# A change to a kernel

A Trainium2 kernel in Tile for eight cores. Each change is traced through the code before it is run; then its result is given, and at the end why.

## The inputs

From the reference program:

~~~python
D_MODEL = 2048
BATCH = 1
SEQ = 512
DEPTH = 1
DEC_BATCH = 1
DEC_SEQ = 1024
PAST_LEN = 128
HEAD_DIM = 64
N_HEADS_A = 16
N_KV_HEADS_A = 4
GROUP_A = N_HEADS_A // N_KV_HEADS_A
WINDOW = 128
BLOCK = 128
N_HEADS_B = 8
D_A = N_HEADS_A * HEAD_DIM
D_KV_A = N_KV_HEADS_A * HEAD_DIM
D_B = N_HEADS_B * 2 * HEAD_DIM
D_MIX = D_A + D_B
SPLIT_WIDTHS = [D_A, D_KV_A, D_KV_A, D_A, D_B, D_B, D_B, D_B]
D_IN_PROJ = sum(SPLIT_WIDTHS)
SPLIT_POINTS = [int(c) for c in np.cumsum(SPLIT_WIDTHS)[:-1]]
NUM_BUCKETS = 32
MAX_DISTANCE = 128
EPS = 1e-6
kernel_name = "hymba_swa_sink_diffattn_t5bias_encoder"
_drawn_inputs = setup_float32
def setup_float32(seed: int = 0) -> dict:
    key = jax.random.key(0)
    ks = jax.random.split(key, 13)
    f32 = jnp.float32
    return {
        "x_prompt": jax.random.normal(ks[0], (BATCH, SEQ, D_MODEL), f32),
        "x_sample": jax.random.normal(ks[1], (DEC_BATCH, DEC_SEQ, D_MODEL), f32),
        "norm_g": 1.0 + 0.05 * jax.random.normal(ks[2], (DEPTH, D_MODEL), f32),
        "w_in": jax.random.normal(ks[3], (DEPTH, D_MODEL, D_IN_PROJ), f32) * D_MODEL ** -0.5,
        "w_out": jax.random.normal(ks[4], (DEPTH, D_MIX, D_MODEL), f32) * D_MIX ** -0.5,
        "sink": 0.5 * jax.random.normal(ks[5], (DEPTH, N_HEADS_A), f32),
        "lambda_q1": 0.1 * jax.random.normal(ks[6], (DEPTH, HEAD_DIM), f32),
        "lambda_k1": 0.1 * jax.random.normal(ks[7], (DEPTH, HEAD_DIM), f32),
        "lambda_q2": 0.1 * jax.random.normal(ks[8], (DEPTH, HEAD_DIM), f32),
        "lambda_k2": 0.1 * jax.random.normal(ks[9], (DEPTH, HEAD_DIM), f32),
        "subln_g": 1.0 + 0.05 * jax.random.normal(ks[10], (DEPTH, 2 * HEAD_DIM), f32),
        "rel_bias": 0.1 * jax.random.normal(ks[11], (NUM_BUCKETS, N_HEADS_A + N_HEADS_B), f32),
        "final_g": 1.0 + 0.05 * jax.random.normal(ks[12], (D_MODEL,), f32),
    }
def setup_float32(seed=0):
    import zlib
    import numpy as np
    out = dict(_drawn_inputs(seed))
    spreads = {}
    factors = {'sink': 8.0, 'lambda_q1': 6.483, 'lambda_k2': 8.0, 'subln_g': 3.083}
    for name, (base, spread) in spreads.items():
        noise = np.random.default_rng([zlib.crc32(name.encode()), seed]).standard_normal(out[name].shape)
        drawn = base * np.exp(spread * noise) if base else spread * noise
        out[name] = __import__('jax').numpy.asarray(drawn.astype(out[name].dtype))
    for name, factor in factors.items():
        out[name] = (out[name] * factor).astype(out[name].dtype)
    return out
def setup_inputs():
    return {k: jnp.asarray(v).astype(jnp.bfloat16) for k, v in setup_float32(0).items()}
~~~

## The kernel

This version passes the check below. Parts that the changes do not touch are left out, as marked.

~~~python
import numpy as np
import ml_dtypes
from concourse import bass, mybir
from concourse.libnrt import PhysicalAddress, get_dma_mask_from_physical, logical_to_physical_core_id
BF = mybir.dt.bfloat16
F32 = mybir.dt.float32
ACTF = mybir.ActivationFunctionType
OP = mybir.AluOpType
AX = mybir.AxisListType
GROUPS = [list(range(8))]
D = 2048
EPS = 1e-6
KB_ = 1024
L_MIN, L_MAX = 1e-20, 1e20
B_MIN, B_MAX = 2e-9, 5e8
def input_shard_spec():
    return {}
def _bucket(rel):
    n = abs(rel)
    if n < 8:
        b = n
    else:
        b = 15
        for lo, hi, v in ((8, 12, 8), (12, 16, 9), (16, 23, 10), (23, 32, 11), (32, 46, 12), (46, 64, 13), (64, 91, 14)):
            if lo <= n < hi:
                b = v
    return b + (16 if rel > 0 else 0)
def _consts():
    oh = np.zeros((32, 512), np.float32)
    mask = np.ones((3, 512), np.float32)
    for i in range(511):
        rel = 255 - i
        oh[_bucket(rel), i] = 1.0
        if abs(rel) > 128:
            mask[0:2, i] = 0.0
    ident = np.eye(128, dtype=np.float32)
    anti = ident[::-1].copy()
    pair = (np.arange(128)[:, None] % 32 == np.arange(128)[None, :] % 32).astype(np.float32) / D
    bf = ml_dtypes.bfloat16
    ohr = np.zeros_like(oh)
# ... lines 41 to 43 left out
    amask[:, :511] = amask[:, 510::-1]
    return oh.astype(bf), mask, ident.astype(bf), anti.astype(bf), pair, ohr.astype(bf), amask
def kernel(tc, ins, outs):
    nc = tc.nc
# ... lines 48 to 52 left out
    c_pair = nc.inline_tensor(pair_np, name="c_pair")
    w_in = ins["w_in"][0]
    w_out = ins["w_out"][0]
    xs = ins["x_sample"][0]
    xp = ins["x_prompt"][0]
    c_ohr = nc.inline_tensor(ohr_np, name="c_ohr")
    c_amask = nc.inline_tensor(amask_np, name="c_amask")
    u_dram = nc.dram_tensor("u_scratch", [3, 512], BF)
    u2_dram = nc.dram_tensor("u2_scratch", [3, 512], BF)
    pidS = nc.sync.partition_id()
    pidV = nc.vector.partition_id()
    pidA = nc.scalar.partition_id()
    with (
        tc.sbuf_pool(name="map", bufs=1) as mp,
        tc.sbuf_pool(name="keep", bufs=1) as kp,
        tc.sbuf_pool(name="work", bufs=2) as wk,
        tc.psum_pool(name="psum", bufs=1) as ps,
    ):
        def mtile(shape, dt, name, off):
            return mp.tile(shape, dt, name=name, offset=off)
        xT = [mtile([128, 8, 8, 128], BF, f"xT{b}", b * 16 * KB_) for b in range(3)]
        Wt = mtile([128, 16, 384], BF, "Wt", 48 * KB_)
        Wg = mtile([128, 16, 448], BF, "Wg", 60 * KB_)
        xown = [mtile([128, 2, 1024], BF, f"xown{b}", (112 + 4 * b) * KB_) for b in range(3)]
        mine = [mtile([128, 8, 128], BF, f"mine{b}", (108, 110, 116)[b] * KB_) for b in range(3)]
        kvg = [mtile([128, 8, 4, 64], BF, "kvg0", 100 * KB_), mtile([128, 8, 4, 64], BF, "kvg1", 104 * KB_),
               kp.tile([128, 8, 4, 64], BF, name="kvg2")]
        WO_OFF = [0, 4, 8, 12, 116, 120, 124, 16, 20, 24, 28, 48, 52, 56, 32, 36]
        man = tc.manual_schedule(engines={mybir.EngineType.PE, mybir.EngineType.Pool, mybir.EngineType.DVE, mybir.EngineType.Activation, mybir.EngineType.SP})
        man.__enter__()
        xsrc = [xs[0:512], xs[512:1024], xp]
        par = pidS % 2
        x2_first = []
        def load_x(b):
            rows = bass.ds((pidS // 2) * 128, 128)
            x2_first[:] = [nc.sync.dma_start(out=xown[b][:, 0, :], in_=xsrc[b][rows, bass.ds(par * 1024, 1024)])]
            nc.sync.dma_start(out=xown[b][:, 1, :], in_=xsrc[b][rows, bass.ds((1 - par) * 1024, 1024)])
        load_x(0)
        ident = kp.tile([128, 128], BF, name="ident")
        nc.scalar.dma_start(out=ident[:], in_=c_id[:, :])
        grow = kp.tile([8, 128], BF, name="grow")
        nc.sync.dma_start(out=grow[:], in_=ins["norm_g"][0].rearrange("(k p) -> k p", p=128)[bass.ds(par * 8, 8), :])
        w_k = w_in.rearrange("(k p) c -> p k c", p=128)
        def load_w(k0, k1, q=nc.sync):
            sl = slice(k0, k1)
            o = []
            pid = pidS if q is nc.sync else pidA
            own = lambda c0: bass.ds(pid * 128 + c0, 128)
            kv = bass.ds((pid // 2) * 64 + (pid % 2) * 256 + 1024, 64)
            for dst, src in ((Wt[:, sl, 0:128], own(2560)), (Wt[:, sl, 128:256], own(3584)), (Wt[:, sl, 256:384], own(0)),
                             (Wg[:, sl, 0:128], own(1536)), (Wg[:, sl, 128:256], own(4608)), (Wg[:, sl, 256:384], own(5632)),
                             (Wg[:, sl, 384:448], kv)):
                o.append(q.dma_start(out=dst, in_=w_k[:, sl, src]))
            return o
        load_w(0, 4)
        w_after = load_w(8, 12)
        oh = mtile([32, 512], BF, "oh", 76 * KB_)
        nc.sync.dma_start(out=oh[:], in_=c_oh[:, :])
        mask = mtile([3, 512], F32, "mask", 77 * KB_)
        nc.sync.dma_start(out=mask[:], in_=c_mask[:, :])
        anti = kp.tile([128, 128], BF, name="anti")
        nc.sync.dma_start(out=anti[:], in_=c_anti[:, :])
        rb = kp.tile([32, 3], BF, name="rb")
        nc.sync.dma_start(out=rb[:, 0:2], in_=ins["rel_bias"][:, bass.ds(pidS * 2, 2)])
        nc.sync.dma_start(out=rb[:, 2:3], in_=ins["rel_bias"][:, bass.ds(pidS + 16, 1)])
        load_w(4, 6)
        load_x(1)
        load_w(6, 8)
        load_w(12, 14)
        bcon = kp.tile([128, 4], BF, name="bcon")
        lam4 = kp.tile([128, 4, 64], BF, name="lam4")
        subr = kp.tile([128, 128], BF, name="subr")
        pair = kp.tile([128, 128], F32, name="pair")
        def small_consts():
            first = nc.sync.dma_start(out=bcon[:, 0:1], in_=ins["rel_bias"][15:16, bass.ds(pidS + 16, 1)].partition_broadcast(128))
            nc.sync.dma_start(out=bcon[:, 1:2], in_=ins["rel_bias"][31:32, bass.ds(pidS + 16, 1)].partition_broadcast(128))
            nc.sync.dma_start(out=bcon[:, 2:4], in_=ins["sink"][0:1, bass.ds(pidS * 2, 2)].partition_broadcast(128))
            nc.sync.dma_start(out=subr[:], in_=ins["subln_g"][0:1, :].partition_broadcast(128))
            for i, n in enumerate(("lambda_q1", "lambda_k1", "lambda_q2", "lambda_k2")):
                nc.sync.dma_start(out=lam4[:, i, :], in_=ins[n][0:1, :].partition_broadcast(128))
            nc.sync.dma_start(out=pair[:], in_=c_pair[:, :])
            return first
        wz = mtile([128, 512], BF, "wz", 120 * KB_)
        nc.vector.memset(wz[:], 0.0)
        warm = kp.tile([128, 8], F32, name="warm")
        nc.vector.memset(warm[:, bass.ds((pidV // 2) * 2, 1)], 0.0)
        neghalf = kp.tile([128, 1], F32, name="neghalf")
        nc.vector.memset(neghalf[:], -0.5)
        obs = [kp.tile([128, 129], F32, name=f"ob{i}") for i in range(3)]
        for i in range(3):
            nc.vector.memset(obs[i][:, 128:129], (128 * EPS) ** 0.5)
        gT = kp.tile([128, 8], F32, name="gT")
        pg = ps.tile([128, 8], BF, name="pg", tag="tp")
        nc.tensor.transpose(pg[:], grow[:], ident[0:8, 0:8])
        def warm_up(n, nm):
            dz = ps.tile([128, 512], F32, name=f"dz{nm}", tag="pv")
            for _ in range(n):
                nc.tensor.matmul(dz[:], lhsT=wz[:, 0:128], rhs=wz[:], start=True, stop=True)
        warm_up(7, 0)
        mas = [kp.tile([128, 8, 2, 32], BF, name=f"ma{u}") for u in range(6)]
        cm1 = tc.collective(replica_groups=GROUPS, shared_outs=[t[:] for t in xT] + [t[:] for t in mas[:3]] + [t[:] for t in kvg], sems=14)
        cc1 = cm1.__enter__()
        def hold(inst, until, why):
            tc.add_manual_dep(inst, until.name, mybir.DependencyInfo(mybir.DependencyClass.Sync, mybir.DependencyReason.DATA), reason=why)
        def prep_stats(b):
            x2 = xown[b]
            junk = mtile([128, 1024], BF, f"junkA{b}", 124 * KB_)
            junk2 = mtile([128, 1024], BF, f"junkB{b}", 126 * KB_)
            ss = wk.tile([128, 2], F32, name=f"ss{b}", tag="ssx")
            nc.scalar.activation(junk[:], x2[:, 1, :], ACTF.Square, scale=D ** -0.5, accum_out=ss[:, 0:1])
            nc.vector.tensor_tensor_reduce(out=junk2[:], in0=x2[:, 0, :], in1=x2[:, 0, :], scale=1.0 / D, scalar=0.0,
                                           op0=OP.mult, op1=OP.add, accum_out=ss[:, 1:2])
            ms = wk.tile([128, 1], F32, name=f"ms{b}", tag="msx")
            nc.vector.tensor_scalar(ms[:], ss[:, 0:1], ss[:, 1:2], EPS, OP.add, OP.add)
            rr = wk.tile([128, 1], F32, name=f"rr{b}", tag="rrx")
            nc.gpsimd.tensor_tensor(rr[:], ms[:], neghalf[:], OP.pow)
            dg = wk.tile([128, 256], BF, name=f"dg{b}", tag="mx")
            nc.vector.tensor_scalar(dg[:, 0:128], ident[:], rr[:], None, OP.mult)
            DG[b] = dg
            if b == 0:
                nc.vector.tensor_copy(gT[:], pg[:])
        DG = {}
        def prep_tr(b, qs=(0, 1)):
            x2 = xown[b]
            for q in qs:
                pt = ps.tile([128, 4, 128], F32, name=f"pt{b}{q}", tag="st" if b == 0 else "tp", bufs=2 if b == 0 else 1)
                for k in range(4):
                    kk = 4 * q + k
                    nc.tensor.matmul(pt[:, k, :], lhsT=x2[:, 0, kk * 128:kk * 128 + 128], rhs=DG[b][:, 0:128], start=True, stop=True)
                cuts = (0, 1, 2, 4) if b == 0 and q == 0 else (0, 4)
                for k0, k1 in zip(cuts, cuts[1:]):
                    kk, st_ = 4 * q + k0, k1 - k0
                    ev = nc.vector.tensor_tensor(mine[b][:, kk:kk + st_, :], pt[:, k0:k0 + st_, :],
                                                 gT[:, kk:kk + st_].unsqueeze(2).broadcast_to([128, st_, 128]), OP.mult)
                if b == 0 and q == 1:
                    hold(w_after[0].ins, ev.ins, "weights behind the first gather")
                if b == 2:
                    gather(b, ((4 * q, 4 * q + 4, 2 * b + 1 + q),))
        def gather(b, pieces, after=None):
            incs = []
            for lo, hi, q in pieces:
                incs.append(cc1.remote_dma_broadcast_einops(xT[b][:, :, lo:hi, :], mine[b][:, lo:hi, :], remote_sem=cc1.sems[q],
                                                            repeat="R p k f -> S p R k f"))
                if after is not None:
                    hold(cc1.triggers[-1].ins, after.ins, "second half behind the weights")
            for (lo, hi, q), inc in zip(pieces, incs):
                cc1.wait_inc(cc1.sems[q], inc, acquire=[xT[b][:, :, lo:hi, :]])
        prep_stats(0)
        prep_tr(0)
        gather(0, ((0, 1, 13), (1, 2, 0), (2, 4, 1)))
        warm_up(5, 1)
        E = kp.tile([128, 3, 384], BF, name="E")
        Hk = kp.tile([128, 3, 384], BF, name="Hk")
        ok3 = kp.tile([3, 1], F32, name="ok3")
        okp = kp.tile([128, 1], F32, name="okp")
        allok = kp.tile([128, 8, 1], F32, name="allok")
        flag = kp.tile([1, 1], mybir.dt.int32, name="flag")
        lall = kp.tile([128, 12, 4], F32, name="lall")
        ones = kp.tile([128, 1], F32, name="ones")
        def in_range(out, v, lo, hi, nm, a=None):
            p, f = v.shape[0], v.free_size()
            if a is None:
                a = wk.tile([p, f], F32, name=f"ra{nm}", tag=f"ra{nm}", bufs=1)
            nc.vector.tensor_scalar(a[:], v, lo, None, OP.is_ge)
            nc.vector.scalar_tensor_tensor(a[:], v, hi, a[:], OP.is_le, OP.mult)
            nc.vector.tensor_reduce(out, a[:], AX.X, OP.min)
        def u_table():
            pu = ps.tile([3, 512], F32, name="pu", tag="tp")
            nc.tensor.matmul(pu[:], lhsT=rb[:], rhs=oh[:], start=True, stop=True)
            uf = mtile([3, 512], F32, "uf", 79 * KB_)
            nc.scalar.activation(uf[:], pu[:], ACTF.Exp)
            in_range(ok3[:], uf[:], B_MIN, B_MAX, "u", mtile([3, 512], F32, "rau", 82 * KB_))
            ub = mtile([3, 512], BF, "ub", 81 * KB_)
            nc.vector.tensor_tensor(ub[:], uf[:], mask[:], OP.mult)
            nc.gpsimd.dma_start(out=u_dram[:, :], in_=ub[:])
        def hk_load():
            for h in range(3):
                base = u_dram[h:h + 1, 0:384]
                src = bass.AP(tensor=base.tensor, offset=base.offset, ap=[[1, 128], [1, 384]])
                nc.gpsimd.dma_start(out=Hk[:, h, :], in_=src)
        def e_table(h):
            if True:
                pe = ps.tile([128, 384], F32, name=f"pe{h}", tag="tp")
                nc.tensor.matmul(pe[:], lhsT=anti[:], rhs=Hk[:, h, :], start=True, stop=True)
                nc.vector.tensor_copy(E[:, h, :], pe[:])
        SEQ = [(0, 1024), (1024, 512)]
        qA = kp.tile([128, 1536], BF, name="qA")
        qB = kp.tile([128, 1536], BF, name="qB")
        kB = kp.tile([128, 1536], BF, name="kB")
        kA = kp.tile([128, 1536], BF, name="kA")
        vv = kp.tile([128, 12, 194], BF, name="vv")
        g2 = kp.tile([128, 12, 256], BF, name="g2")
        nc.gpsimd.memset(vv[:, :, 64:65], 1.0)
        nc.gpsimd.memset(vv[:, :, 193:194], 1.0)
        SLOT = {"qB": 0, "kB": 128, "qA": 256}
        QK = {"qA": qA, "qB": qB, "kB": kB}
        KORD = [0, 1, 2, 3, 8, 9, 10, 11, 4, 5, 6, 7, 12, 13, 14, 15]
        def mm_T(acc, b, nm, k):
            nc.tensor.matmul(acc, lhsT=Wt[:, k, SLOT[nm]:SLOT[nm] + 128], rhs=xT[b][:, k // 8:8:2, k % 8, :], start=(k == KORD[0]), stop=(k == KORD[-1]))
        def mm_tok(acc, b, i, k, c0=0, c1=448):
            nc.tensor.matmul(acc, lhsT=xT[b][:, 2 * i + k // 8, k % 8, :], rhs=Wg[:, k, c0:c1], start=(k == KORD[0]), stop=(k == KORD[-1]))
        def ev_T(acc, b, nm):
            nc.scalar.copy(QK[nm][:, b * 512:b * 512 + 512], acc)
        def ev_v(acc, t):
            nc.vector.tensor_copy(vv[:, t, 65:193], acc[:, 128:256])
        def ev_gate(t):
            nc.gpsimd.tensor_tensor(g2[:, t, 128:256], g2[:, t, 128:256], sub4[:], OP.mult)
        def ev_tok(acc, b, i, gate=True):
            t = b * 4 + i
            th = wk.tile([128, 2, 128], F32, name=f"th{t}", tag="th", bufs=2)
            gsrc = bass.AP(tensor=acc.tensor, offset=acc.offset, ap=[acc.ap[0], [256, 2], [1, 128]])
            nc.scalar.activation(th[:], gsrc, ACTF.Tanh, scale=0.5)
            nc.vector.scalar_tensor_tensor(g2[:, t, :].rearrange("p (s c) -> p s c", s=2), th[:], 1.0, gsrc, OP.add, OP.mult)
            if gate:
                ev_gate(t)
                ev_v(acc, t)
        def kv_send(b, srcs):
            kvm = wk.tile([128, 4, 64], BF, name=f"kvm{b}", tag="kvm", bufs=2)
            for dst, src in srcs:
                nc.vector.tensor_copy(kvm[:, dst, :], src)
            inc = cc1.remote_dma_broadcast_einops(kvg[b][:], kvm[:], remote_sem=cc1.sems[10 + b], repeat="R p t d -> S p R t d")
            cc1.wait_inc(cc1.sems[10 + b], inc, acquire=[kvg[b][:]])
        KD = {}
        def kv_recv(b):
            sl = (pidV // 2) * 2
            kd = wk.tile([128, 4, 2, 64], BF, name=f"kd{b}", tag="kd", bufs=1)
            nc.vector.tensor_copy(kd[:], kvg[b][:, bass.ds(sl, 1), :, :].rearrange("p r t d -> p (r t) d").unsqueeze(2).broadcast_to([128, 4, 2, 64]))
            nc.vector.tensor_copy(vv[:, 4 * b:4 * b + 4, 0:64], kvg[b][:, bass.ds(sl + 1, 1), :, :].rearrange("p r t d -> p (r t) d"))
            KD[b] = kd
        def tr_k(b):
            kd = KD[b]
            pk = ps.tile([128, 4, 128], BF, name=f"pk{b}", tag="tp")
            for i in range(4):
                nc.tensor.transpose(pk[:, i, :], kd[:, i, :, :].rearrange("p a d -> p (a d)"), ident[:])
            nc.vector.tensor_copy(kA[:, b * 512:b * 512 + 512], pk[:].rearrange("p t c -> p (t c)"))
        PB = {}
        PBOFF = [76, 80, 84, 88, 92, 96, 100, 112]
        def b_scores(s, kb, q0):
            t0, n = SEQ[s]
            nb = n // 128
            if q0 == 0:
                if s == 1:
                    PB[s, kb] = mtile([128, 2, 512], BF, f"PBp{kb}", (104 + 2 * kb) * KB_)
                else:
                    PB[s, kb] = mtile([128, 2, 1024], BF, f"PBs{kb}", PBOFF[kb] * KB_)
            pb = PB[s, kb]
            if True:
                st = ps.tile([128, 2, 512], F32, name=f"stB{s}{kb}{q0}", tag="st", bufs=2)
                for c in range(2):
                    nc.tensor.matmul(st[:, c, :], lhsT=kB[64 * c:64 * c + 64, t0 + kb * 128:t0 + kb * 128 + 128],
                                     rhs=qB[64 * c:64 * c + 64, t0 + q0:t0 + q0 + 512], start=True, stop=True)
                a, z = q0 // 128, q0 // 128 + 4
                segs = [(a, min(z, kb - 1), bconf[:, 1:2]), (max(a, kb - 1), min(z, kb + 2), None), (max(a, kb + 2), z, bconf[:, 0:1])]
                for lo, hi, bias in segs:
                    if lo >= hi:
# ... lines 308 to 317 left out
        PA = {}
        def a_scores(s, kb):
# ... lines 320 to 324 left out
            st = ps.tile([128, 2, 512], F32, name=f"stA{s}{kb}", tag="st", bufs=2)
# ... lines 326 to 328 left out
            pa = wk.tile([128, 2, 384], BF, name=f"PA{s}{kb}", tag="PA", bufs=8)
# ... lines 330 to 332 left out
        def new_mT(u):
            return wk.tile([128, 8, 2, 32], BF, name=f"mT{u}", tag="mT", bufs=3)
        MX = {}
        def pv_block(s, qb, tag="pv"):
# ... lines 337 to 340 left out
            if tag == "st":
                pv = ps.tile([128, 2, 512], F32, name=f"pv{t}", tag=tag, bufs=2)[:, 0, :]
            else:
                pv = ps.tile([128, 512], F32, name=f"pv{t}", tag=tag, bufs=nbuf)
# ... lines 345 to 357 left out
        def pv_tail(t, pv):
            rc = wk.tile([128, 4], F32, name=f"rc{t}", tag="rc", bufs=4)
            nc.vector.reciprocal(rc[:], lall[:, t, :])
            nc.vector.tensor_tensor(rc[:], rc[:], mul4[:], OP.mult)
            t1 = wk.tile([128, 128], F32, name=f"t1{t}", tag="t1")
            nc.scalar.activation(t1[:], pv[:, 194:322], ACTF.Copy, scale=rc[:, 2:3])
            ob = obs[t % 3]
            nc.vector.scalar_tensor_tensor(ob[:, 0:128], pv[:, 323:451], rc[:, 3:4], t1[:], OP.mult, OP.add)
            mx = wk.tile([128, 256], BF, name=f"mx{t}", tag="mx")
            for h in range(2):
                nc.vector.scalar_tensor_tensor(mx[:, 64 * h:64 * h + 64], pv[:, 129 * h:129 * h + 64], rc[:, h:h + 1],
                                               g2[:, t, 64 * h:64 * h + 64], OP.mult, OP.mult)
            oj = wk.tile([128, 129], BF, name=f"oj{t}", tag="oj")
            sB = wk.tile([128, 1], F32, name=f"sB{t}", tag="sB", bufs=4)
            nc.scalar.activation(oj[:], ob[:], ACTF.Square, scale=128 ** -0.5, accum_out=sB[:])
            rB = wk.tile([128, 1], F32, name=f"rB{t}", tag="rB", bufs=4)
            nc.gpsimd.tensor_tensor(rB[:], sB[:], neghalf[:], OP.pow)
            MX[t] = (mx, ob, rB)
        def mix_b(t):
            mx, ob, rB = MX[t]
            nc.vector.scalar_tensor_tensor(mx[:, 128:256], ob[:, 0:128], rB[:], g2[:, t, 128:256], OP.mult, OP.mult)
        def tr_m(t, mT, mixed=False):
            if not mixed:
                mix_b(t)
            mx = MX[t][0]
            pm = ps.tile([128, 2, 128], BF, name=f"pm{t}", tag="tp")
            for a in range(2):
                nc.tensor.transpose(pm[:, a, :], mx[:, 128 * a:128 * a + 128], ident[:])
            qi = t % 2
            nc.vector.tensor_copy(mT[:, 4 * qi:4 * qi + 4, :, :].rearrange("p s a t -> p a s t"),
                                  pm[:].rearrange("p a (s t) -> p a s t", s=4))
        def a2a(u, mT):
            cc, sem = (cc1, 7 + u) if u < 3 and not CC2 else (CC2[-1], 6 + u)
            inc = cc.remote_dma_broadcast_einops(mas[u][:], mT[:], remote_sem=cc.sems[sem], rearrange="R p S a t -> S p R a t")
            cc.wait_inc(cc.sems[sem], inc, acquire=[mas[u][:]])
        CC2 = []
        accs = []
        accs.append(ps.tile([128, 512], F32, name="ip0", tag="mm", bufs=2))
        accs.append(ps.tile([128, 512], F32, name="ip1", tag="mm", bufs=2))
        s0 = ps.tile([128, 2, 512], F32, name="ip2", tag="st", bufs=2)
        s1 = ps.tile([128, 2, 512], F32, name="ip3", tag="st", bufs=2)
        a6 = ps.tile([128, 512], F32, name="ip6", tag="pv")
        views = [accs[0][:], accs[1][:], s0[:, 0, :], s0[:, 1, :], s1[:, 0, :], s1[:, 1, :], a6[:]]
        for j, k in enumerate(KORD):
            for i, nm in enumerate(("qB", "kB", "qA")):
                mm_T(views[i], 0, nm, k)
            for i in range(4):
                mm_tok(views[3 + i][:, 0:448], 0, i, k)
            if j == 4:
                u_table()
            if j == 0:
                gather(0, ((4, 8, 2),), w_after[4])
            if j == 7:
                prep_stats(1)
                w_last = load_w(14, 16, nc.scalar)
            if j == 9:
                prep_tr(1, (0,))
            if j == 10:
                prep_tr(1, (1,))
                gather(1, ((0, 4, 3), (4, 8, 4)), w_last[3])
                hold(small_consts().ins, cc1.triggers[-1].ins, "small loads behind the second gather")
                load_x(2)
                hk_load()
        fgb = kp.tile([128, 512], BF, name="fgb")
        xres = kp.tile([128, 6, 512], BF, name="xres")
        def out_consts():
            for j in range(4):
                hs = slice(32 * j, 32 * j + 32)
                cs = slice(512 * j, 512 * j + 512)
                nc.sync.dma_start(out=fgb[hs, :], in_=ins["final_g"][cs].unsqueeze(0).partition_broadcast(32))
                nc.sync.dma_start(out=xres[hs, 0:4, :], in_=xs.rearrange("(u t) c -> t u c", u=4)[bass.ds(pidS * 32, 32), :, cs])
                nc.sync.dma_start(out=xres[hs, 4:6, :], in_=xp.rearrange("(u t) c -> t u c", u=2)[bass.ds(pidS * 32, 32), :, cs])
        for i, nm in enumerate(("qB", "kB", "qA")):
            ev_T(views[i], 0, nm)
        kv_send(0, [(i, views[3 + i][:, 384:448]) for i in range(4)])
        for i in range(4):
# ... lines 434 to 436 left out
        sub4 = kp.tile([128, 128], BF, name="sub4")
        bconf = kp.tile([128, 2], F32, name="bconf")
        es4 = kp.tile([128, 4], F32, name="es4")
        lj = kp.tile([128, 64], F32, name="lj")
        ls = kp.tile([128, 2], F32, name="ls")
        mul4 = kp.tile([128, 4], F32, name="mul4")
        out_consts()
        def consts_a():
            nc.vector.tensor_copy(bconf[:], bcon[:, 0:2])
            nc.vector.tensor_scalar(sub4[:], subr[:], 0.4, None, OP.mult)
            nc.vector.memset(es4[:], 0.0)
            nc.vector.memset(mul4[:, 0:2], 0.5)
            nc.vector.memset(mul4[:, 2:3], 1.0)
        def consts_b():
            for i in range(2):
                nc.vector.tensor_tensor_reduce(out=lj[:], in0=lam4[:, 2 * i, :], in1=lam4[:, 2 * i + 1, :], scale=1.0, scalar=0.0,
                                               op0=OP.mult, op1=OP.add, accum_out=ls[:, i:i + 1])
        def consts_c():
            nc.scalar.activation(es4[:, 0:2], bcon[:, 2:4], ACTF.Exp)
            nc.scalar.activation(ls[:], ls[:], ACTF.Exp)
        def consts_d():
            nc.vector.tensor_tensor(mul4[:, 3:4], ls[:, 1:2], ls[:, 0:1], OP.subtract)
            nc.vector.tensor_scalar(mul4[:, 3:4], mul4[:, 3:4], -0.2, None, OP.add)
        w_ok = w_out.rearrange("(k p) c -> p k c", p=128)
        WO = {}
        def load_wo(lo, hi):
            t = mtile([128, hi - lo, 2048], BF, f"wo{lo}", WO_OFF[lo] * KB_)
            nc.sync.dma_start(out=t[:], in_=w_ok[:, lo:hi, :])
            for kc in range(lo, hi):
                WO[kc] = t[:, kc - lo, :]
        KVB = {}
        def groups(b):
            out = []
            def eighth(box, mk, one, fin, q):
                def go():
                    if q == 0:
                        box.append(mk())
                    for k in KORD[2 * q:2 * q + 2]:
                        one(box[0][:], k)
                    if q == 7:
                        fin(box[0][:])
                return go
            for nm in ("kB", "qB", "qA"):
                box = []
                mk = lambda nm=nm: ps.tile([128, 512], F32, name=f"ac{nm}{b}", tag="mm", bufs=2)
                for q in range(8):
                    out.append((0.53, 0.48 * (q == 7), eighth(box, mk, lambda a, k, nm=nm: mm_T(a, b, nm, k), lambda a, nm=nm: ev_T(a, b, nm), q)))
                if nm == "kB":
                    for i in range(4):
                        def kv_quarter(i=i, box=KVB.setdefault(b, [])):
                            if i == 0:
                                box.append(ps.tile([128, 4, 64], F32, name=f"akv{b}", tag="mm", bufs=2))
                            for k in KORD:
                                mm_tok(box[0][:, i, :], b, i, k, 384, 448)
                            if i == 3:
                                kv_send(b, [(slice(0, 4), box[0][:])])
                        out.append((0.53, 0.0, kv_quarter))
            for i in range(4):
                box = []
                mk = lambda i=i: ps.tile([128, 512], F32, name=f"at{b}{i}", tag="mm", bufs=2)
# ... lines 497 to 499 left out
        def run(groups_, fills):
            for i, g in enumerate(groups_):
                g()
                for f in fills.get(i, ()):
                    f()
        def plan(groups_, units, events, t_act):
            EV_ACT = {"ps": 1.1, "c": 0.2}
            t, free, todo = 0.0, [t_act, t_act], list(units)
            done = {}
            def more(limit, need=2):
                nonlocal t, t_act
                while todo and "E2" in done:
# ... lines 512 to 515 left out
                    for b, u in enumerate(ready):
# ... lines 517 to 520 left out
                        free[b] = t_act + 0.25
            done[None] = 0.0
            for i, (pe, act, g) in enumerate(groups_):
                g()
# ... lines 525 to 536 left out
        B = lambda s, kb, q0=0: (lambda: b_scores(s, kb, q0))
        A = lambda s, kb: (lambda: a_scores(s, kb))
        TK = lambda b: (lambda: tr_k(b))
        KR = lambda b: (lambda: kv_recv(b))
        def half(gs):
            cuts = [(0, 4), (4, 8), (8, 10), (10, 12)] + [(i, i + 4) for i in range(12, len(gs), 4)]
            return [lambda lo=lo, hi=hi: [g[2]() for g in gs[lo:hi]] for lo, hi in cuts]
        ucost = lambda s, kb, q0: 0.95 + 0.2 * ((q0 // 128 < kb - 1) + (q0 // 128 + 4 > kb + 2))
        bu = lambda kb, q0, dep: (dep, 0.0, 0.27, ucost(0, kb, q0), B(0, kb, q0))
        au = lambda kb, dep: (dep, 0.0, 0.2, 0.8, A(0, kb))
        units = [bu(kb, 0, None) for kb in range(4)] + [bu(4, 0, 7), bu(5, 0, 7)] + [au(kb, "k0") for kb in range(3)]
        units += [bu(0, 512, 19), bu(1, 512, 19), bu(6, 0, 7), bu(2, 512, 19), bu(3, 512, 19), bu(7, 0, 7), au(3, "k1")]
        units += [bu(4, 512, 19), au(4, "k1"), bu(5, 512, 19), au(5, "k1"), bu(6, 512, 19), au(6, "k1"), bu(7, 512, 19), au(7, "k1")]
        W_ = lambda lo, hi: ("w", lambda: load_wo(lo, hi))
        ET = lambda h: (f"E{h}", lambda: e_table(h))
        plan(groups(1), units, {
# ... lines 553 to 556 left out
            21: [("c", consts_b)],
            27: [("c", consts_c)],
            33: [("c", consts_d)],
            13: [("r", KR(0))],
            17: [("k0", TK(0))],
            18: [("ps", lambda: prep_stats(2))],
            25: [("r", KR(1)), ("p", lambda: prep_tr(2, (0,)))],
            28: [("p", lambda: prep_tr(2, (1,)))],
            31: [("k1", TK(1))],
            34: [W_(0, 2)],
            42: [W_(2, 4)],
            50: [W_(4, 7)],
        }, 4.0)
        man.__exit__(None, None, None)
        mTs = [new_mT(u) for u in range(6)]
        PV = lambda s, qb, tag="pv": (lambda: pv_block(s, qb, tag))
        TM = lambda t, mT: (lambda: tr_m(t, mT))
        def SEND(b, mT):
            return lambda: a2a(b, mT)
        run(half(groups(2)), {
            0: [PV(0, 0), lambda: load_wo(7, 9)],
            1: [lambda: load_wo(9, 11)],
# ... lines 579 to 594 left out
        YOFF = [40, 60, 68, 76, 84, 92]
        YA = [mtile([128, 8, 512], BF, f"yall{u}", YOFF[u] * KB_) for u in range(6)]
        PY = {}
        FAST = 4
        def op_part(u, lo, hi):
            if lo == 0:
                PY[u] = ps.tile([128, 512], F32, name=f"py{u}", tag="mm", bufs=2)
            py, ma = PY[u], mas[u]
            if lo == 0 and u >= FAST:
                for j in range(4):
                    nc.tensor.matmul(py[32 * j:32 * j + 32, :], lhsT=ident[:, 32 * j:32 * j + 32], rhs=xres[:, u, :],
                                     start=True, stop=False, tile_position=(0, 32 * j))
            for kc in range(lo, hi):
                a, r = kc // 8, kc % 8
                for j in range(4):
                    nc.tensor.matmul(py[32 * j:32 * j + 32, :], lhsT=ma[:, r, a, :], rhs=WO[kc][:, j * 512:j * 512 + 512],
                                     start=(kc == 0 and u < FAST), stop=(kc == 15), tile_position=(0, 32 * j))
        FIN = {}
        def op_fin(u):
            py = PY[u]
            z = wk.tile([128, 512], F32, name=f"z{u}", tag="z")
            zj = wk.tile([128, 512], BF, name=f"zj{u}", tag="zj")
            zs = wk.tile([128, 1], F32, name=f"zs{u}", tag="zs")
            if u < FAST:
                nc.vector.tensor_tensor(z[:], py[:], xres[:, u, :], OP.add)
            nc.scalar.activation(zj[:], z[:] if u < FAST else py[:], ACTF.Square, accum_out=zs[:])
            FIN[u] = (z, zs)
        ZR = {}
        def op_out(u):
            z, zs = FIN[u]
            pz = ps.tile([128, 1], F32, name=f"pz{u}", tag="tp")
            nc.tensor.matmul(pz[:], lhsT=pair[:], rhs=zs[:], start=True, stop=True)
            zr = wk.tile([128, 1], F32, name=f"zr{u}", tag="zr")
            zm = wk.tile([128, 1], F32, name=f"zm{u}", tag="zm")
            nc.vector.tensor_scalar(zm[:], pz[:], EPS, None, OP.add)
            if u >= FAST:
                nc.vector.tensor_tensor(z[:], PY[u][:], fgb[:], OP.mult)
            nc.gpsimd.tensor_tensor(zr[:], zm[:], neghalf[:], OP.pow)
            ZR[u] = zr
        def op_send(u):
            z, zr = FIN[u][0], ZR[u]
            y = wk.tile([128, 512], BF, name=f"y{u}", tag="y")
# ... lines 637 to 644 left out
            if True:
                for arm in tc.SwitchCoreId([mybir.EngineType.Pool, mybir.EngineType.SP], n=256):
# ... lines 647 to 653 left out
                    if rank == 0:
                        total = sum(bin(get_dma_mask_from_physical(p, phys[0])).count("1") for p in phys)
                        cc.wait_inc(cc.sems[u], total, acquire=[yall[:]])
                        for j in range(4):
                            nc.sync.dma_start(out=o.rearrange("(r t) c -> t r c", t=32)[:, :, j * 512:j * 512 + 512], in_=yall[32 * j:32 * j + 32, :, :])
# ... lines 659 to 663 left out
        OP_ = lambda u, lo: (lambda: op_part(u, lo, lo + 2))
        FI = lambda u: (lambda: op_fin(u))
        OU = lambda u: (lambda: op_out(u))
        OS = lambda u: (lambda: op_send(u))
        def check_local():
            nc.vector.memset(ones[:], 1.0)
            in_range(okp[:], lall[:].rearrange("p t m -> p (t m)"), L_MIN, L_MAX, "l")
            nc.vector.tensor_tensor(okp[0:3, :], okp[0:3, :], ok3[:], OP.mult)
            inc = CC2[0].remote_dma_broadcast_einops(allok[:], okp[:], remote_sem=CC2[0].sems[12], repeat="R p f -> S p R f")
            CC2[0].wait_inc(CC2[0].sems[12], inc, acquire=[allok[:]])
        def check_all():
            oks = wk.tile([128, 1], F32, name="oks", tag="oks", bufs=1)
            nc.vector.tensor_reduce(oks[:], allok[:].rearrange("p r f -> p (r f)"), AX.X, OP.add)
            pf = ps.tile([1, 1], F32, name="pf", tag="tp")
            nc.tensor.matmul(pf[:], lhsT=oks[:], rhs=ones[:], start=True, stop=True)
            nc.vector.tensor_scalar(flag[:], pf[:], 1023.5, None, OP.is_lt)
        MB = lambda t: (lambda: mix_b(t))
        TP = lambda t, mT: (lambda: tr_m(t, mT, True))
        run([OP_(u, lo) for u in range(6) for lo in range(0, 16, 2)], {
            0: [TM(7, mTs[3]), SEND(3, mTs[3])],
            1: [PV(1, 0)],
            5: [MB(8), PV(1, 1, "st")],
            7: [TP(8, mTs[4])],
            8: [FI(0)],
# ... lines 688 to 714 left out
        with tc.If(unsafe != 0):
# ... lines 716 to 719 left out
            pu = ps.tile([3, 512], F32, name="pu2", tag="tp")
# ... lines 721 to 729 left out
            for h in range(3):
                pe = ps.tile([128, 384], F32, name=f"pf{h}", tag="tp")
# ... lines 732 to 738 left out
            def safe_block(s, qb):
# ... lines 740 to 742 left out
                pv = ps.tile([128, 512], F32, name=f"spv{t}", tag="pv")
                for m in range(4):
                    is_a, i = m < 2, m % 2
                    rows = slice(64 * i, 64 * i + 64)
                    st = ps.tile([128, 2, 512], F32, name=f"sst{t}{m}", tag="st", bufs=2)
# ... lines 748 to 761 left out
                    mx_ = wk.tile([128, 2], F32, name=f"smx{t}{m}", tag="smx")
# ... lines 763 to 770 left out
                    for kb in range(lo, hi):
                        pt = ps.tile([128, 128], BF, name=f"spt{t}{m}{kb}", tag="tp")
# ... lines 773 to 796 left out
~~~

## The check

Each version is built for the chip and then run in the instruction-level simulator with its race detector on. The run must end, and the outputs must be finite and agree with the reference within bounds. A version can fail by a data race, a semaphore race, a deadlock, NaN or inf, wrong values, a read of memory that it has not written, or a refusal by the build. The simulator fills memory that was never written with NaN and refuses most reads of bytes that still belong to an earlier tile. Tile gives a tile its slot at its first write; tiles of one tag take their slots in the order in which the code first writes them, while other ready work may be reordered; a deadlock over slots is found when the kernel is built.

## Change 1, to the kernel above

~~~diff
--- before.py
+++ after.py
@@ -73,7 +73,7 @@
         xT = [mtile([128, 8, 8, 128], BF, f"xT{b}", b * 16 * KB_) for b in range(3)]
         Wt = mtile([128, 16, 384], BF, "Wt", 48 * KB_)
         Wg = mtile([128, 16, 448], BF, "Wg", 60 * KB_)
-        xown = [mtile([128, 2, 1024], BF, f"xown{b}", (112 + 4 * b) * KB_) for b in range(3)]
+        xown = [mtile([128, 1024], BF, f"xown{b}", (112, 114, 118)[b] * KB_) for b in range(3)]
         mine = [mtile([128, 8, 128], BF, f"mine{b}", (108, 110, 116)[b] * KB_) for b in range(3)]
         kvg = [mtile([128, 8, 4, 64], BF, "kvg0", 100 * KB_), mtile([128, 8, 4, 64], BF, "kvg1", 104 * KB_),
                kp.tile([128, 8, 4, 64], BF, name="kvg2")]
@@ -81,17 +81,15 @@
         man = tc.manual_schedule(engines={mybir.EngineType.PE, mybir.EngineType.Pool, mybir.EngineType.DVE, mybir.EngineType.Activation, mybir.EngineType.SP})
         man.__enter__()
         xsrc = [xs[0:512], xs[512:1024], xp]
-        par = pidS % 2
         x2_first = []
         def load_x(b):
-            rows = bass.ds((pidS // 2) * 128, 128)
-            x2_first[:] = [nc.sync.dma_start(out=xown[b][:, 0, :], in_=xsrc[b][rows, bass.ds(par * 1024, 1024)])]
-            nc.sync.dma_start(out=xown[b][:, 1, :], in_=xsrc[b][rows, bass.ds((1 - par) * 1024, 1024)])
+            rows = bass.ds(pidS * 64, 64)
+            x2_first[:] = [nc.sync.dma_start(out=xown[b][:], in_=xsrc[b][rows, :].rearrange("r (h c) -> h r c", h=2))]
         load_x(0)
         ident = kp.tile([128, 128], BF, name="ident")
         nc.scalar.dma_start(out=ident[:], in_=c_id[:, :])
-        grow = kp.tile([8, 128], BF, name="grow")
-        nc.sync.dma_start(out=grow[:], in_=ins["norm_g"][0].rearrange("(k p) -> k p", p=128)[bass.ds(par * 8, 8), :])
+        grow = kp.tile([16, 128], BF, name="grow")
+        nc.sync.dma_start(out=grow[:], in_=ins["norm_g"][0].rearrange("(k p) -> k p", p=128))
         w_k = w_in.rearrange("(k p) c -> p k c", p=128)
         def load_w(k0, k1, q=nc.sync):
             sl = slice(k0, k1)
@@ -141,49 +139,56 @@
         obs = [kp.tile([128, 129], F32, name=f"ob{i}") for i in range(3)]
         for i in range(3):
             nc.vector.memset(obs[i][:, 128:129], (128 * EPS) ** 0.5)
-        gT = kp.tile([128, 8], F32, name="gT")
-        pg = ps.tile([128, 8], BF, name="pg", tag="tp")
-        nc.tensor.transpose(pg[:], grow[:], ident[0:8, 0:8])
         def warm_up(n, nm):
             dz = ps.tile([128, 512], F32, name=f"dz{nm}", tag="pv")
             for _ in range(n):
                 nc.tensor.matmul(dz[:], lhsT=wz[:, 0:128], rhs=wz[:], start=True, stop=True)
         warm_up(7, 0)
+        gT = kp.tile([128, 16], F32, name="gT")
+        pg = ps.tile([128, 16], BF, name="pg", tag="tp")
+        nc.tensor.transpose(pg[:], grow[:], ident[0:16, 0:16])
+        halves = mtile([128, 2, 64], F32, "halves", 121 * KB_)
+        nc.vector.tensor_tensor(halves[:], ident[:, 0:64].unsqueeze(1).broadcast_to([128, 2, 64]),
+                                ident[:, 64:128].unsqueeze(1).broadcast_to([128, 2, 64]), OP.add)
         mas = [kp.tile([128, 8, 2, 32], BF, name=f"ma{u}") for u in range(6)]
         cm1 = tc.collective(replica_groups=GROUPS, shared_outs=[t[:] for t in xT] + [t[:] for t in mas[:3]] + [t[:] for t in kvg], sems=14)
         cc1 = cm1.__enter__()
         def hold(inst, until, why):
             tc.add_manual_dep(inst, until.name, mybir.DependencyInfo(mybir.DependencyClass.Sync, mybir.DependencyReason.DATA), reason=why)
+        DG, SS = {}, {}
         def prep_stats(b):
             x2 = xown[b]
-            junk = mtile([128, 1024], BF, f"junkA{b}", 124 * KB_)
-            junk2 = mtile([128, 1024], BF, f"junkB{b}", 126 * KB_)
-            ss = wk.tile([128, 2], F32, name=f"ss{b}", tag="ssx")
-            nc.scalar.activation(junk[:], x2[:, 1, :], ACTF.Square, scale=D ** -0.5, accum_out=ss[:, 0:1])
-            nc.vector.tensor_tensor_reduce(out=junk2[:], in0=x2[:, 0, :], in1=x2[:, 0, :], scale=1.0 / D, scalar=0.0,
+            junk = mtile([128, 512], BF, f"junkA{b}", 124 * KB_)
+            junk2 = mtile([128, 512], BF, f"junkB{b}", 126 * KB_)
+            ss = SS[b] = wk.tile([128, 2], F32, name=f"ss{b}", tag="ssx")
+            nc.scalar.activation(junk[:], x2[:, 512:1024], ACTF.Square, scale=D ** -0.5, accum_out=ss[:, 0:1])
+            nc.vector.tensor_tensor_reduce(out=junk2[:], in0=x2[:, 0:512], in1=x2[:, 0:512], scale=1.0 / D, scalar=0.0,
                                            op0=OP.mult, op1=OP.add, accum_out=ss[:, 1:2])
+            if b == 0:
+                nc.vector.tensor_copy(gT[:].rearrange("p (k h) -> p h k", h=2), pg[:].rearrange("p (h k) -> p h k", h=2))
+        def prep_rr(b):
+            pss = ps.tile([128, 2], F32, name=f"pss{b}", tag="st" if b == 0 else "tp", bufs=2 if b == 0 else 1)
+            nc.tensor.matmul(pss[:], lhsT=halves[:].rearrange("p a c -> p (a c)"), rhs=SS[b][:], start=True, stop=True)
             ms = wk.tile([128, 1], F32, name=f"ms{b}", tag="msx")
-            nc.vector.tensor_scalar(ms[:], ss[:, 0:1], ss[:, 1:2], EPS, OP.add, OP.add)
+            nc.vector.tensor_reduce(ms[:], pss[:], AX.X, OP.add)
             rr = wk.tile([128, 1], F32, name=f"rr{b}", tag="rrx")
-            nc.gpsimd.tensor_tensor(rr[:], ms[:], neghalf[:], OP.pow)
+            nc.gpsimd.tensor_scalar(rr[:], ms[:], EPS, -0.5, OP.add, OP.pow)
             dg = wk.tile([128, 256], BF, name=f"dg{b}", tag="mx")
             nc.vector.tensor_scalar(dg[:, 0:128], ident[:], rr[:], None, OP.mult)
             DG[b] = dg
-            if b == 0:
-                nc.vector.tensor_copy(gT[:], pg[:])
-        DG = {}
         def prep_tr(b, qs=(0, 1)):
             x2 = xown[b]
             for q in qs:
                 pt = ps.tile([128, 4, 128], F32, name=f"pt{b}{q}", tag="st" if b == 0 else "tp", bufs=2 if b == 0 else 1)
                 for k in range(4):
                     kk = 4 * q + k
-                    nc.tensor.matmul(pt[:, k, :], lhsT=x2[:, 0, kk * 128:kk * 128 + 128], rhs=DG[b][:, 0:128], start=True, stop=True)
+                    nc.tensor.matmul(pt[:, k, :], lhsT=x2[:, kk * 128:kk * 128 + 128], rhs=DG[b][:, 0:128], start=True, stop=True)
                 cuts = (0, 1, 2, 4) if b == 0 and q == 0 else (0, 4)
                 for k0, k1 in zip(cuts, cuts[1:]):
                     kk, st_ = 4 * q + k0, k1 - k0
-                    ev = nc.vector.tensor_tensor(mine[b][:, kk:kk + st_, :], pt[:, k0:k0 + st_, :],
-                                                 gT[:, kk:kk + st_].unsqueeze(2).broadcast_to([128, st_, 128]), OP.mult)
+                    ev = nc.vector.tensor_tensor(mine[b][:, kk:kk + st_, :].rearrange("p k (h r) -> p (k h) r", h=2),
+                                                 pt[:, k0:k0 + st_, :].rearrange("p k (h r) -> p (k h) r", h=2),
+                                                 gT[:, 2 * kk:2 * kk + 2 * st_].unsqueeze(2).broadcast_to([128, 2 * st_, 64]), OP.mult)
                 if b == 0 and q == 1:
                     hold(w_after[0].ins, ev.ins, "weights behind the first gather")
                 if b == 2:
@@ -198,6 +203,8 @@
             for (lo, hi, q), inc in zip(pieces, incs):
                 cc1.wait_inc(cc1.sems[q], inc, acquire=[xT[b][:, :, lo:hi, :]])
         prep_stats(0)
+        prep_rr(0)
+        warm_up(1, 2)
         prep_tr(0)
         gather(0, ((0, 1, 13), (1, 2, 0), (2, 4, 1)))
         warm_up(5, 1)
@@ -248,9 +255,9 @@
         QK = {"qA": qA, "qB": qB, "kB": kB}
         KORD = [0, 1, 2, 3, 8, 9, 10, 11, 4, 5, 6, 7, 12, 13, 14, 15]
         def mm_T(acc, b, nm, k):
-            nc.tensor.matmul(acc, lhsT=Wt[:, k, SLOT[nm]:SLOT[nm] + 128], rhs=xT[b][:, k // 8:8:2, k % 8, :], start=(k == KORD[0]), stop=(k == KORD[-1]))
+            nc.tensor.matmul(acc, lhsT=Wt[:, k, SLOT[nm]:SLOT[nm] + 128], rhs=xT[b][:, :, k % 8, k // 8 * 64:k // 8 * 64 + 64], start=(k == KORD[0]), stop=(k == KORD[-1]))
         def mm_tok(acc, b, i, k, c0=0, c1=448):
-            nc.tensor.matmul(acc, lhsT=xT[b][:, 2 * i + k // 8, k % 8, :], rhs=Wg[:, k, c0:c1], start=(k == KORD[0]), stop=(k == KORD[-1]))
+            nc.tensor.matmul(acc, lhsT=xT[b][:, 2 * i:2 * i + 2, k % 8, k // 8 * 64:k // 8 * 64 + 64], rhs=Wg[:, k, c0:c1], start=(k == KORD[0]), stop=(k == KORD[-1]))
         def ev_T(acc, b, nm):
             nc.scalar.copy(QK[nm][:, b * 512:b * 512 + 512], acc)
         def ev_v(acc, t):
@@ -410,6 +417,8 @@
             if j == 7:
                 prep_stats(1)
                 w_last = load_w(14, 16, nc.scalar)
+            if j == 8:
+                prep_rr(1)
             if j == 9:
                 prep_tr(1, (0,))
             if j == 10:
@@ -560,6 +569,7 @@
             13: [("r", KR(0))],
             17: [("k0", TK(0))],
             18: [("ps", lambda: prep_stats(2))],
+            22: [("p", lambda: prep_rr(2))],
             25: [("r", KR(1)), ("p", lambda: prep_tr(2, (0,)))],
             28: [("p", lambda: prep_tr(2, (1,)))],
             31: [("k1", TK(1))],
~~~

### Trace

1. Hunks in order.
 - `xown` becomes three [128,1024] bf16 tiles at 112, 114 and 118 KiB.
 - `load_x` takes 64 rows per core in one DMA. `par` goes. `grow` becomes [16,128].
 - `gT` and `pg` grow to 16 columns and move after `warm_up(7, 0)`. A new `halves` tile, f32 [128,2,64], sits at 121 KiB.
 - `prep_stats` keeps the squares and the `gT` copy. New `prep_rr` adds PSUM tile `pss` (tag "st" for b=0, "tp" otherwise) and a Pool `tensor_scalar` pow.
 - `prep_tr` drops one index and scales with 2·st_ blocks of 64.
 - Call sites: `prep_rr(0)`, `warm_up(1, 2)`, `prep_rr(1)` at j==8, `prep_rr(2)` at event 22.
 - `mm_T` indexes `xT` by all ranks and `mm_tok` by two, both in 64-wide halves.

2. Map bytes. Each `xown` is 1024·2 = 2048 bytes per partition, so the tiles cover 112–114, 114–116 and 118–120 KiB. `mine` covers 108–110, 110–112 and 116–118. `wz` is 512·2 = 1 KiB at 120–121. `halves` is 128·4 = 512 bytes, 121–121.5. `junkA` and `junkB` are 1 KiB each at 124 and 126. None of these overlap. Later owners: `PBs7` at 112–116 covers `xown0` and `xown1`, but it is first written inside `plan`, after `prep_tr(1,(1,))` at j==10. `load_wo(4, 7)` covers 116–128 and is placed at event 50, after `prep_rr(2)` at 22 and `prep_tr(2,(1,))` at 28. Its write follows the last reads of `halves`, `xown2` and `mine2` through Tile's tracked dependencies. No stale owner arises.

3. The load. `xsrc[b][rows, :].rearrange("r (h c) -> h r c", h=2)` has shape [2,64,1024] and goes to `xown[b][:]` of [128,1024]. Both hold 131072 elements; walked in order, partition h·64+r receives row 64·pid+r, columns h·1024 to h·1024+1023. For pid 7 the rows are 448–511, inside 512. Is the SBUF side legal? The Trainium skill on DMA warns about later dimensions that step partitions on the SBUF side; here that side is a plain tile and the blocking is on the DRAM side, which it recommends. The source dimension of 2 limits the engines used, a matter of speed. Whether `dma_start` insists on equal ranks is not printed, so that is a residual risk and not a finding.

4. The gain. `grow` row 8h+k holds columns h·1024+k·128 onward. `nc.tensor.transpose(pg[:], grow[:], ident[0:16, 0:16])` gives `pg[p, 8h+k]`, with K=16 and an even count of 16 bf16 outputs. The copy writes `gT[p, 2k+h]` from `pg[p, 8h+k]`. It is on DVE in `prep_stats(0)`, before any `prep_tr`. `pg` is the first "tp" tile in the printed lines and is read before `pu` needs the slot at j==4.

5. The statistics. ACT squares columns 512–1023 with scale D**-0.5, hence 1/D after squaring; DVE sums columns 0–511 with 1/D. `halves[p,a,c] = ident[p,c] + ident[p,64+c]`, which is 1 exactly when p%64 == c, for both values of a. So `pss[j,:]` adds `SS` of partitions j%64 and j%64+64, the two column halves of one row. The reduction over two columns gives the full mean square on both partitions. Who writes before the read? `ss` column 0 is ACT's, column 1 DVE's, and `halves` is written in full after `ident` arrives by DMA. The matmul is f32 by f32 with two columns, the form that `pair` by `zs` already has; `pss` is read by DVE, not Pool.

6. Pool's `tensor_scalar(rr, ms, EPS, -0.5, OP.add, OP.pow)` computes (ms+EPS)^-0.5. Its operands are SBUF [128,1] tiles and immediates, so the bar on GpSimd in PSUM is not touched. Pool already runs `OP.pow` in `tensor_tensor`. The Trainium skill does not say whether the scalar form takes pow, so this stays a small doubt.

7. Transposition. `pt[c,k,j] = x2[j, kk*128+c]·rr[j]`, with j = 64h+r. The view "p k (h r) -> p (k h) r" has k step 128 and h step 64, so it merges. For b=0 and q=0 the cuts give st_ 1, 1, 2 and block index 2k+h, starting in `gT` at 0, 2 and 4; for q=1 kk=4, st_=4, `gT[:, 8:16]`. Every block meets its own h and k. The part of `mine` that a gather sends is covered in full before it.

8. The consumers. After the gather `xT[p, R, k, 64h+r]` is row 64R+r, column 1024h+128k+p. `mm_T` at k=0 takes [128,8,64] at offset 0; at k=10 index 2, columns 64–127; at k=15 index 7. The free order R·64+r is the token number, 512 in all. `Wt[:, k]` is rows 128k = 1024h+128(k%8), which agrees. `mm_tok` for i=3 takes ranks 6 and 7, tokens 384–511, M=128. Is a stationary operand with two free dimensions legal? The SBUF page of the Trainium skill says that an operand is a start plus step and count pairs with partitions from dim 0, so the steps 1024 and 1 fit the encoding. `KORD` still begins with k%8 in 0–3, then 4–7, the gather pieces; each `acquire` covers all ranks for those k.

9. PSUM slots and cycles. For b=0, "st" with two slots gives `pss0`, `pt00`, `pt01`, then `ip2`, `ip3`. `pt01` needs the slot of `pss0`, freed by the DVE reduction, which precedes the diagonal that `pt00` needs. On PE the order is matmul `pss0`, one `dz2` matmul, then `pt00`; `dz2` has no reader, uses "pv" after `dz0`, and waits on nothing later. For b=1, "tp" goes `pu`, `pss1` (j==8), `pt10`, `pt11`; `pu`'s ACT Exp precedes the ACT square of `prep_stats(1)` in written order. For b=2, `pss2` at 22 follows `prep_stats(2)` at 18 and precedes `pt20` at 25. `dg2` takes the "mx" slot of `dg0`, last read at `prep_tr(0)`. None of these slot waits points forward.

10. Removed names. `par` has no printed reader left. `DG` moves ahead of its first use. `x2_first` is still filled. `plan` is partly left out, so a key 22 among its unseen event lines cannot be excluded; kind "p" is already used at 25 and 28.

11. Weighing. No printed line yields a fault. The riskiest new access is the split-rank read in `mm_tok`; `rows = bass.ds(pidS * 64, 64)` together with `2 * i:2 * i + 2` closes its token order. What remains is builder acceptance of the rank-3 DMA source, of the two-dimensional weights operand and of Pool's scalar pow. The forecast is a pass.

Verdict before the run: it passes the check (chance of passing: 79 in 100).

### Result

The version was refused by the build.

~~~text
AssertionError: tensor_scalar on nc.gpsimd: op0=add and op1=pow must each be one of bypass, add, subtract, mult, max, min, is_equal, is_gt, is_ge, is_le, is_lt, the Pool engine's TENSOR_SCALAR op set (neuron-cc: NCC_IXCG966 "Instruction engine check failed (Pool)"; a bit-vector op pair is a Vector-engine-only form there, NCC_IBIR766). not_equal and the bit-vector ops run on nc.vector.tensor_scalar; divide, pow, mod and abs_max on neither engine's tensor_scalar
~~~

## Trying a fix

Step 6 of the trace named this doubt: whether the scalar form on Pool takes pow. The message settles it: `nc.gpsimd.tensor_scalar(rr[:], ms[:], EPS, -0.5, OP.add, OP.pow)` has op1=pow, outside Pool's listed set, and pow runs on neither engine's `tensor_scalar`. Pow must return to Pool's `tensor_tensor` with `neghalf`.

~~~diff
--- before.py
+++ after.py
@@ -172,6 +172,7 @@
             ms = wk.tile([128, 1], F32, name=f"ms{b}", tag="msx")
             nc.vector.tensor_reduce(ms[:], pss[:], AX.X, OP.add)
+            nc.vector.tensor_scalar(ms[:], ms[:], EPS, None, OP.add)
             rr = wk.tile([128, 1], F32, name=f"rr{b}", tag="rrx")
-            nc.gpsimd.tensor_scalar(rr[:], ms[:], EPS, -0.5, OP.add, OP.pow)
+            nc.gpsimd.tensor_tensor(rr[:], ms[:], neghalf[:], OP.pow)
             dg = wk.tile([128, 256], BF, name=f"dg{b}", tag="mx")
             nc.vector.tensor_scalar(dg[:, 0:128], ident[:], rr[:], None, OP.mult)
~~~

Pool again runs the `tensor_tensor` pow that the version before the change ran, on `ms` and `neghalf`, both f32 [128,1] in SBUF. EPS is added once, by a DVE `tensor_scalar` in place on `ms`, after the two halves are summed, and no tile or byte is added. The refusal came early in the build, so it may have hidden a second one: the DMA source with h outermost, the two-dimensional weights operand in `mm_tok`, or a race. These unseen checks carry most of the remaining risk. Chance of passing: 77 in 100.

The patched version was refused by the build.

~~~text
AssertionError: matmul: the stationary operand (lhsT) lowers to [[8192, 128], [1024, 2], [1, 64]], which must be a [K, M] pattern with exactly one free dimension (got 3 dims including the partition dim); slice or rearrange lhsT so its free dims merge (the compiler back end: "RHS AP can only have one free dimension")
~~~

### A second try, on top of the first

The first fault is gone; another that it hid now shows. The message rejects a stationary operand [[8192, 128], [1024, 2], [1, 64]] because it has two free dimensions. It comes from `mm_tok`: `xT[b][:, 2 * i:2 * i + 2, k % 8, ...]` takes two ranks, 1024 elements apart, and 64 columns of each. These merge only at a rank step of 64, while one rank's block is 8·128. Change 1 set this off by halving each rank's tokens to 64. The repair must supply one free dimension per operand and keep token order. Two matmuls per k do so, one per rank, into output partitions 0-63 and 64-127. This leaves the gathers' layout alone. `mm_T` reads `xT` as the moving operand, and the other printed `lhsT` operands merge.

~~~diff
--- before.py
+++ after.py
@@ -259,5 +259,7 @@
             nc.tensor.matmul(acc, lhsT=Wt[:, k, SLOT[nm]:SLOT[nm] + 128], rhs=xT[b][:, :, k % 8, k // 8 * 64:k // 8 * 64 + 64], start=(k == KORD[0]), stop=(k == KORD[-1]))
         def mm_tok(acc, b, i, k, c0=0, c1=448):
-            nc.tensor.matmul(acc, lhsT=xT[b][:, 2 * i:2 * i + 2, k % 8, k // 8 * 64:k // 8 * 64 + 64], rhs=Wg[:, k, c0:c1], start=(k == KORD[0]), stop=(k == KORD[-1]))
+            for s in range(2):
+                nc.tensor.matmul(acc[64 * s:64 * s + 64, :], lhsT=xT[b][:, 2 * i + s, k % 8, k // 8 * 64:k // 8 * 64 + 64], rhs=Wg[:, k, c0:c1],
+                                 start=(k == KORD[0]), stop=(k == KORD[-1]), tile_position=(0, 64 * s))
         def ev_T(acc, b, nm):
             nc.scalar.copy(QK[nm][:, b * 512:b * 512 + 512], acc)
~~~

Each stationary operand is now [128, 64] with step 1, and output row 64s+r is token 128i+64s+r, as before. The two starts clear different quadrants, so neither half loses its partial sums; `akv` finishes one i before the next starts. The build already traced the DMA source, the first gather and `mm_T` up to this call. The new risk is the 64-column tile position, close to the 32-column one in `op_part`; later races and left-out lines also remain. Chance of passing: 82 in 100.

The patched version passed the check.

The run confirms the patched version, which was not run on a chip: the Pool power, the rank-3 DMA source and the 64-column tile position all pass. The patch cures both faults. Each `mm_tok` call gives up its single 128-column matmul for two of 64 columns. Another place to mend is the layout of `xT`, with ranks 64 elements apart. The first try's "Pow must return to Pool's `tensor_tensor`" is too strong: a ScalarE `Sqrt` followed by `nc.vector.reciprocal` is another form.

## Why change 1 failed

Two rules decide the case, and both come from the build's messages. The first is that an engine may take an op in one instruction form and refuse it in another; `tensor_scalar` takes pow on neither Pool nor the Vector engine. Before the change, `neghalf` and the Pool `tensor_tensor` kept the power in an accepted form. The second is that the stationary operand of a plain matmul, its free dims merged, may have one free dimension only. Before the change, `2 * i + k // 8` was a single rank index, and that rank held all 128 tokens of a stationary operand at step 1.

On a chip. The build refuses this version, so no program exists and nothing reaches a chip.

The trace in hindsight. Step 6 met the first faulty line and went wrong. Its flat statement that the Pool `tensor_scalar` "computes (ms+EPS)^-0.5" is false; an op accepted in one instruction form was taken as probably accepted in another. Step 8 met the second and went wrong too: it concluded that "the steps 1024 and 1 fit the encoding", but how operands are encoded in general does not settle what matmul takes as its stationary operand.

Step 11 listed both among its leftovers and still forecast a pass; its sentence "No printed line yields a fault" was false, since the refused lines stand in `prep_rr` and `mm_tok`. It did call the split-rank read "the riskiest new access", but defended only its token order. A slip without effect stands in step 5: `pair` by `zs` is f32 by f32 but has one column, not two.

The printed kernel gave hints short of proof. Its powers `rr`, `rB` and `zr` are Pool `tensor_tensor` calls against a tile `neghalf` kept only to hold -0.5, although a scalar immediate would have been shorter. Its printed `lhsT` operands are single runs or merge into one, while the two-dimensional slice of `xT` in `mm_T` is the moving operand.

Step 3's doubt about the `[2,64,1024]` source is settled by the patched version, which keeps that source and passes.

To carry over. When a change swaps `tensor_tensor` with a constant tile for `tensor_scalar` with an immediate, check each op against the op set of that instruction on that engine; here `OP.pow` is accepted in Pool's `tensor_tensor` and in neither engine's `tensor_scalar`. When a change splits tokens over more ranks, check that each stationary operand still merges into one free dimension.
